# A change to a kernel

A Trainium2 kernel in Tile. Each change is traced through the code before it is run; then its result is given, and at the end why.

## The inputs

From the reference program:

~~~python
D_MODEL = 1024
BATCH = 1
SEQ = 1024
DEPTH = 1
DEC_BATCH = 1
DEC_SEQ = 64
PAST_LEN = 1024
CHUNK = 64
N_PREV_CHUNKS = 8
BAND_PAST = N_PREV_CHUNKS * CHUNK
BAND = BAND_PAST + CHUNK
HEAD_DIM = 64
H_A = 8
H_B = 8
WIDTH_A = H_A * HEAD_DIM
WIDTH_B = H_B * HEAD_DIM
MIX_WIDTH = WIDTH_A + WIDTH_B
IN_COLS = 3 * WIDTH_A + 3 * WIDTH_B + H_B
REL_CLIP = 128
Q_BLOCK = 128
N_MEM = 256
H_M = 4
HEAD_DIM_M = D_MODEL // H_M
D_FF = 2816
CONV_W = 3
EPS = 1e-6
kernel_name = "hybrid_chunk_band_fox_stream_step"
_drawn_inputs = setup_inputs
def setup_inputs(seed: int = 0) -> dict:
    key = jax.random.key(seed)
    ks = jax.random.split(key, 32)
    f32 = jnp.float32
    L = DEPTH
    la = min(BAND_PAST, PAST_LEN)
    def nrm(k, shape, scale=1.0):
        return jax.random.normal(k, shape, f32) * scale
    def gain(k, shape):
        return 1.0 + 0.1 * nrm(k, shape)
    return {
        'x_prompt': nrm(ks[0], (BATCH, SEQ, D_MODEL)),
        'x_sample': nrm(ks[1], (DEC_BATCH, DEC_SEQ, D_MODEL)),
        'cache_a_k': nrm(ks[2], (L, DEC_BATCH, la, H_A, HEAD_DIM)),
        'cache_a_v': nrm(ks[3], (L, DEC_BATCH, la, H_A, HEAD_DIM)),
        'cache_b_k': nrm(ks[4], (L, DEC_BATCH, PAST_LEN, H_B, HEAD_DIM)),
        'cache_b_v': nrm(ks[5], (L, DEC_BATCH, PAST_LEN, H_B, HEAD_DIM)),
        'cache_b_logf': jax.nn.log_sigmoid(3.0 + nrm(ks[6], (L, DEC_BATCH, PAST_LEN, H_B))),
        'cache_mem_k': nrm(ks[7], (L, DEC_BATCH, N_MEM, H_M, HEAD_DIM_M)),
        'cache_mem_v': nrm(ks[8], (L, DEC_BATCH, N_MEM, H_M, HEAD_DIM_M)),
        'state_conv': nrm(ks[9], (L, DEC_BATCH, CONV_W - 1, D_FF)),
        'mem_prompt': nrm(ks[10], (BATCH, N_MEM, D_MODEL)),
        'w_in': nrm(ks[11], (L, D_MODEL, IN_COLS), D_MODEL ** -0.5),
        'b_f': 3.0 + 0.1 * nrm(ks[12], (L, H_B)),
        'g_qa': gain(ks[13], (L, HEAD_DIM)),
        'g_ka': gain(ks[14], (L, HEAD_DIM)),
        'rel_bias': nrm(ks[15], (L, H_A, 2 * REL_CLIP + 1), 0.1),
        'g_qb': gain(ks[16], (L, HEAD_DIM)),
        'g_kb': gain(ks[17], (L, HEAD_DIM)),
        'w_o': nrm(ks[18], (L, MIX_WIDTH, D_MODEL), MIX_WIDTH ** -0.5),
        'g_norm1': gain(ks[19], (L, D_MODEL)),
        'g_norm2': gain(ks[20], (L, D_MODEL)),
        'g_mem': gain(ks[21], (L, D_MODEL)),
        'w_mq': nrm(ks[22], (L, D_MODEL, D_MODEL), D_MODEL ** -0.5),
        'w_mkv': nrm(ks[23], (L, D_MODEL, 2 * D_MODEL), D_MODEL ** -0.5),
        'g_mq': gain(ks[24], (L, HEAD_DIM_M)),
        'g_mk': gain(ks[25], (L, HEAD_DIM_M)),
        'w_mo': nrm(ks[26], (L, D_MODEL, D_MODEL), D_MODEL ** -0.5),
        'g_norm3': gain(ks[27], (L, D_MODEL)),
        'w_up': nrm(ks[28], (L, D_MODEL, 2 * D_FF), D_MODEL ** -0.5),
        'w_conv': nrm(ks[29], (L, CONV_W, D_FF), CONV_W ** -0.5),
        'b_conv': nrm(ks[30], (L, D_FF), 0.02),
        'w_down': nrm(ks[31], (L, D_FF, D_MODEL), D_FF ** -0.5),
    }
def setup_inputs(seed=0):
    import zlib
    import numpy as np
    out = dict(_drawn_inputs(seed))
    spreads = {}
    factors = {'cache_b_logf': 2.864,
     'g_qa': 7.228,
     'rel_bias': 8.0,
     'g_norm2': 4.99,
     'g_mq': 4.36,
     'b_conv': 5.477}
    for name, (base, spread) in spreads.items():
        noise = np.random.default_rng([zlib.crc32(name.encode()), seed]).standard_normal(out[name].shape)
        drawn = base * np.exp(spread * noise) if base else spread * noise
        out[name] = __import__('jax').numpy.asarray(drawn.astype(out[name].dtype))
    for name, factor in factors.items():
        out[name] = (out[name] * factor).astype(out[name].dtype)
    return out
~~~

## The kernel

This version passes the check below. Parts that the changes do not touch are left out, as marked.

~~~python
from contextlib import ExitStack
import concourse.bass as bass
import concourse.tile as tile
from concourse import mybir
from concourse._compat import with_exitstack
F32 = mybir.dt.float32
F32R = mybir.dt.float32r
ACT = mybir.ActivationFunctionType
ALU = mybir.AluOpType
AX = mybir.AxisListType
PSUM = bass.MemoryType.PSUM
DRAM = bass.MemoryType.DRAM
P = 128
T = 1024
S = 64
N = T + S
D = 1024
KT = 8
NT = T // P
NF = 22
PAIRS = (0, 1, 2, 3, 4, 5, 6, 7)
SAMPLES = (4, 7, 5, 6, 0, 1, 3, 2)
SLOW = 7
LEFT = (0, 0, 0, 15)
PER = (4, 8, 9, 12, 6, 5, 6, 0, 0)
STAGE, MIXES = 4, 8
EPS = 1e-6
NEG = -1e30
# ... lines 29 to 34 stand in the diff
    act, dve, pool, pe = nc.scalar, nc.vector, nc.gpsimd, nc.tensor
    def f32(ap):
        return ap.bitcast(F32)
    act.preload_act_table_set("natural_log_exp_and_others")
    const = ctx.enter_context(tc.tile_pool(name="const", bufs=1, side="left"))
    dram = ctx.enter_context(tc.tile_pool(name="dram", bufs=1, space=DRAM))
# ... lines 41 to 44 left out
    gcol = const.tile([P, 4, KT], F32, name="gcol")
# ... lines 46 to 57 left out
    def rsq(pl, ms, out, n, rows=P):
# ... lines 59 to 61 left out
        act.activation(y, y, ACT.Exp, scale=-0.5)
        dve.tensor_tensor(a, ms, y, op=ALU.mult)
        dve.scalar_tensor_tensor(a, a, -0.5, y, op0=ALU.mult, op1=ALU.mult)
        dve.scalar_tensor_tensor(out, a, 1.5, y, op0=ALU.add, op1=ALU.mult)
    small = ctx.enter_context(tc.tile_pool(name="small", bufs=1, side="left"))
# ... lines 67 to 69 left out
    flog = small.tile([P, 9, 8], F32, name="flog")
    ctok = small.tile([P, NT, 8], F32, name="ctok")
    stok = small.tile([P, 4], F32, name="stok")
    msum, rmem, emem = (small.tile([P, 2], F32, name=x) for x in ("msum", "rmem", "emem"))
# ... lines 74 to 80 stand in the diff
    def bank(tag):
        return ps.tile([P, 512], F32, name=tag, bufs=1 if tag in ("tq", "O") else 2)
    left = ExitStack()
    xp = left.enter_context(tc.tile_pool(name="xp", bufs=1, side="left"))
    wp = left.enter_context(tc.tile_pool(name="wp", bufs=1, side="left"))
    x2 = [xp.tile([P, KT, T], F32R, name=f"x{n}") for n in ("hi", "lo")]
    xs = xp.tile([P, KT, 2, S], F32R, name="xs")
    def load_w(p, k):
        nw = 392 if p == 0 else 384
        raw = wp.tile([P, 392], F32, name="wraw", bufs=4)
        nc.sync.dma_start(raw[:, :nw], i["w0"][k] if p == 0 else i["w1"][p - 1, k])
        return raw
    def split_w(p, k, raw):
        nw = 392 if p == 0 else 384
        hi = wp.tile([P, 392], F32R, name="whi", bufs=12)
        lo = wp.tile([P, 392], F32R, name="wlo", bufs=12)
# ... lines 97 to 111 left out
        dve.tensor_scalar(msum, msum, EPS, None, op0=ALU.add)
        rsq(wk, msum, rmem, 2)
        dve.tensor_scalar(emem, msum, EPS, None, op0=ALU.mult)
# ... lines 115 to 119 left out
    def stats_end(t0, t1):
        ms = wk.tile([P, 9], F32, name="ms1", bufs=2)
# ... lines 122 to 128 left out
            raw = f32(wk.tile([P, 4, 2, P], F32R, name=("pth", "ptl")[z], bufs=2)).rearrange("p k a t -> p k (a t)")
# ... lines 130 to 134 left out
        dst = [xs[:, k, a] for a in range(2)] if c == 4 else [a[:, k, c * 256:(c + 1) * 256] for a in x2]
        split_x(*dst, raw[:, k % 4], k)
    def columns(c, z, raw=None):
        raw = raw or load_x(c, z)
# ... lines 139 to 148 left out
        raw = wa.tile([P, T], F32, name="bias", bufs=2)[:, :784].rearrange("p (k c) -> p k c", k=2)
# ... lines 150 to 167 left out
        def __init__(self):
            self.kh = wa.tile([P, 2, 256], F32R, name="kh", bufs=5)
            self.kl = wa.tile([P, 2, 256], F32R, name="kl", bufs=5)
            self.v = wa.tile([P, 2, 2, 2, 64], F32R, name="v", bufs=5)
            self.q = wa.tile([P, 2, 256], F32R, name="q", bufs=2)
    groups = {}
    def squares(src, rows):
        sq = wk.tile([P, 256], F32, name="sq", bufs=2)
# ... lines 176 to 193 left out
    def gained(hi, lo, src, g, rows=slice(0, P)):
        act.activation(hi, src, ACT.Copy, scale=g)
        dve.scalar_tensor_tensor(lo, src[rows], g[rows], f32(hi[rows]), op0=ALU.mult, op1=ALU.subtract)
# ... lines 197 to 207 left out
    def place(main, subs):
        for n, f in enumerate(main):
            f()
            for at, g in subs:
                if at == n:
                    g()
# ... lines 214 to 223 left out
        raw = wa.tile([P, 256], F32, name="qkraw", bufs=2)
        act.copy(raw, pj[:, 0:256])
        sq = squares(pj[:, 0:256], P)
# ... lines 227 to 262 left out
        sq = squares(sm[:, 0:256], S)
# ... lines 264 to 286 left out
        act.activation(z, z, ACT.Exp, scale=-1.0)
# ... lines 288 to 299 left out
        for c0 in range(0, 9, 4):
# ... lines 301 to 308 left out
        for n, dst in ((T, negc), (N, negs)):
# ... lines 310 to 344 left out
    mixes = {}
    class Attn:
        def __init__(self, p, g, h):
            self.p, self.g, self.h = p, g, h
            self.lo = max(0, 2 * g - 4) if p < 4 else 0
# ... lines 350 to 369 left out
            sp = ps.tile([P, 2, 512], F32, name="S", bufs=1).rearrange("p a b -> p (a b)")
# ... lines 371 to 403 left out
                hi = wk.tile([P, 4, 2, P], F32R, name="pth", bufs=2)
                lo = wk.tile([P, 4, 2, P], F32R, name="ptl", bufs=2)
# ... lines 406 to 442 left out
    todo, late, turns, ends, extra, held = [], [], [], [], [], []
    def substeps(slow=False):
        sc = todo[0].scores() if todo else []
# ... lines 446 to 449 left out
        first = held[:]
# ... lines 451 to 486 left out
        subs = substeps()
# ... lines 488 to 495 left out
    left = ExitStack()
    mp = left.enter_context(tc.tile_pool(name="mp", bufs=1, side="left"))
    kmd = dram.tile([4, 2, P, 256], F32, name="kmd")
    vmd = dram.tile([2, P, T], F32, name="vmd")
    mem = [mp.tile([P, KT, 256], F32R, name=f"m{n}") for n in ("hi", "lo")]
# ... lines 501 to 503 left out
        raw = wk.tile([P, N], F32, name="s", bufs=4)[:, :1024].rearrange("p (k t) -> p k t", k=4)
# ... lines 505 to 508 left out
        raw = mp.tile([P, 4, 256], F32, name="mwraw", bufs=2)
# ... lines 510 to 512 left out
        raw = wraw[n, y // 2][:, 2 * (y % 2):2 * (y % 2) + 2]
        hi = mp.tile([P, 2, 256], F32R, name="mwhi", bufs=6)
        lo = mp.tile([P, 2, 256], F32R, name="mwlo", bufs=6)
# ... lines 516 to 532 left out
        rows_ = slice(t * P, (t + 1) * P)
# ... lines 534 to 537 left out
            sq = wk.tile([P, 256], F32, name="sq", bufs=2)
# ... lines 539 to 556 left out
    class Sample:
        def __init__(self, p):
            self.p = p
            self.ctx = 512 if p < 4 else T
            self.nc = self.ctx // 512
            self.ck, self.cv = (i["cak"], i["cav"]) if p < 4 else (i["cbk"], i["cbv"])
# ... lines 563 to 624 left out
            sp = ps.tile([P, 2, 512], F32, name="S", bufs=1)
# ... lines 626 to 650 left out
            hi = wk.tile([P, 4, 2, P], F32R, name="pth", bufs=2)[:, :, c % 2]
            lo = wk.tile([P, 4, 2, P], F32R, name="ptl", bufs=2)[:, :, c % 2]
# ... lines 653 to 657 left out
        def sum(self, c):
            last = c == self.nc
            if c == 0:
                self.op = ps.tile([P, 2, P], F32, name="O", bufs=1).rearrange("p a b -> p (a b)")
            rows_, n = (S, 1) if last else (P, 4)
# ... lines 663 to 668 left out
                t = wk.tile([P, 64], F32, name="st", bufs=2)
# ... lines 670 to 674 left out
        def out(self):
            tq = bank("PT").rearrange("p (a b) -> p a b", a=4)
# ... lines 677 to 680 left out
    line = []
# ... lines 682 to 710 left out
    assert not (todo or late or turns or ends)
    heads.close()
    rest = ExitStack()
    mq = rest.enter_context(tc.tile_pool(name="mq", bufs=1, side="right"))
    smix = mq.tile([P, 8, S], F32, name="smix")
# ... lines 716 to 725 stand in the diff
        def fetch(self):
            while len(self.raws) < 3 and self.n + len(self.raws) < len(srcs):
                raw = self.pl.tile([P, 4, P], F32, name="raw", bufs=3)
                nc.sync.dma_start(raw, srcs[self.n + len(self.raws)])
                self.raws.append(raw)
        def upto(self, n):
            while self.n < min(n, len(srcs)):
                raw = self.raws.pop(0)
# ... lines 734 to 748 stand in the diff
                pe.matmul(out()[:, :cn], w[a][:, k % 4], x[b][k][:, c0:c0 + cn], start=k == 0 and n == 0, stop=k == KT - 1 and n == 2)
            if end and k % 4 == 3:
                stream.done(j + k // 4)
        return [lambda k=k: piece(k) for k in range(KT)]
# ... lines 753 to 759 stand in the diff
            return self.t
    mixr = []
    first = [Product(2 * m, mixr, c, c == 2) for m, c in ((0, 0), (0, 1))]
    def parts(pl, name):
        return [[pl.tile([P, N + 4], F32R, name=f"{name}{x}{k}")[:, :N] for k in range(KT)] for x in range(2)]
# ... lines 765 to 774 stand in the diff
        raws = {}
        def load_mix(k):
            raws[k] = stage.tile([P, T], F32, name="mraw", bufs=STAGE)
            nc.sync.dma_start(raws[k], mixd[k])
        def split_mix(k):
            act.copy(mixr[0][k][:, 0:T], raws[k])
            dve.tensor_tensor(mixr[1][k][:, 0:T], raws[k], f32(mixr[0][k][:, 0:T]), op=ALU.subtract)
# ... lines 782 to 787 left out
        return ha, [lambda k=k: split_load(k) for k in range(KT)], x
    old, mixes_todo, ha = [], [], None
    todo = first[:]
    for x in range(len(samples) + 1):
        if not line and ha is None:
            ha, mixes_todo, early_x = open_left()
        cur = samples[x] if x < len(samples) else None
        nxt = samples[x + 1] if x + 1 < len(samples) else None
# ... lines 796 to 802 left out
        subs = new[:1] + old[:1] + new[1:2] + old[1:2] + new[2:3] + old[2:-1] + new[3:] + fin[:1] + old[-1:] + fin[1:]
# ... lines 804 to 817 left out
    for k in range(KT):
        act.copy(mixr[0][k][:, T:N], smix[:, k])
        dve.tensor_tensor(mixr[1][k][:, T:N], smix[:, k], f32(mixr[0][k][:, T:N]), op=ALU.subtract)
    rest.close()
    right.close()
    x1d = dram.tile([8, P, N], F32, name="x1d")
    xd = dram.tile([8, P, N], F32, name="x2d")
    hb = ctx.enter_context(tc.tile_pool(name="hb", bufs=1, side="right"))
# ... lines 826 to 838 stand in the diff
        r = deferred[:]
        deferred.clear()
        return r
    def project(j, x, order, firsts, res, out, nxt, gi, accs, after):
        acc = [row(tag) for tag in accs]
        for n, (m, c) in enumerate(order):
            c0, cn = CHUNKS[c]
            xr = row("qhi", 768)
            xr, xo = xr[:, 0:cn], xr[:, 384:384 + cn]
            if firsts and n == 0:
                xr = early_x
            else:
                nc.sync.dma_start(xr, res[m, :, c0:c0 + cn])
            if n < len(firsts):
                g = firsts[n]
            else:
                g = Product(j + 2 * m, x, c, c == 2, "PT" if firsts and n < 4 else "pj")
            yield g
            g = g.t[:, :cn]
            dve.tensor_tensor(xo, g, xr, op=ALU.add)
            nc.sync.dma_start(out[m, :, c0:c0 + cn], xo)
            hi, lo = (nxt[z][m][:, c0:c0 + cn] for z in range(2))
            act.activation(hi, xo, ACT.Copy, scale=gcol[:, gi, m:m + 1])
            dve.scalar_tensor_tensor(lo, xo, gcol[:, gi, m:m + 1], f32(hi), op0=ALU.mult, op1=ALU.subtract)
            if m == 0:
                act.activation(acc[c][:, :cn], xo, ACT.Square, scale=1.0 / 32)
            else:
                sq = row("qlo", cn)
                act.activation(sq, xo, ACT.Square, scale=1.0 / 32)
                pool.tensor_tensor(acc[c][:, :cn], acc[c][:, :cn], sq, op=ALU.add)
            if m == KT - 1:
                deferred.append((4, lambda c=c: after(c, acc[c])))
# ... lines 871 to 877 stand in the diff
        for t in range(3):
            rows = min(P, cn - t * P)
            pe.matmul(st[:rows, t], acc[:, t * P:t * P + rows], ones[:, 0:2], start=True, stop=True)
            dve.tensor_scalar(e2[:rows, 3 * c + t:3 * c + t + 1], st[:rows, t, 0:1], EPS, EPS, op0=ALU.add, op1=ALU.mult)
    for n, g in enumerate(project(0, mixr, ORDER, first, i["xT"], x1d, h2, 1, ("kSh", "kSl", "vSh"), after_o)):
        if n > 1 or g in todo:
            place(g.pieces, take())
# ... lines 885 to 891 stand in the diff
            return (kmd if what[1] == "P" else i["cmk"])[h].rearrange("d p t -> p d t")
        return (vmd if what[1] == "P" else i["cmv"])[:, :, h * 256:(h + 1) * 256].rearrange("b p d -> p b d")
    def load_kv(h, what):
        kvraw[h, what] = f32(tmp("kvraw", [P, 2, 256]))
        nc.sync.dma_start(kvraw[h, what], kv_src(h, what))
    def split_kv(h, what):
        raw = kvraw.pop((h, what))
        kv[h, what] = [tmp(what + x, [P, 2, 256]) for x in "hl"]
        act.copy(kv[h, what][0], raw)
        pool.tensor_tensor(kv[h, what][1], raw, f32(kv[h, what][0]), op=ALU.subtract)
    class Mem:
        def __init__(self, h, c):
            self.h, self.c = h, c
            self.c0, self.cn = CHUNKS[c]
            self.rows = [min(P, self.cn - t * P) for t in range(3)]
            self.parts = [(0, 384, "P")] if c < 2 else [(0, 256, "P"), (256, 320, "S")]
        def query(self):
# ... lines 909 to 912 left out
            for d in range(2):
                g = Product(16 + 4 * h + 2 * d, h2, self.c, self.c == 2)
                def end(d=d, g=g):
# ... lines 916 to 924 left out
        def norm(self):
            st = bank("PT").rearrange("p (t z) -> p t z", z=2)
            ms = pl.tile([P, 3], F32, name="ms", bufs=2)
# ... lines 928 to 939 left out
                self.sp = ps.tile([P, 2, 512], F32, name="S", bufs=1)
# ... lines 941 to 962 left out
        def turn(self, t):
# ... lines 964 to 969 left out
            if t == 2:
                for b in range(2):
                    act.copy(self.p2[0][:, b, :cn], self.pts[b][:, :cn])
                    dve.tensor_tensor(self.p2[1][:, b, :cn], self.pts[b][:, :cn], f32(self.p2[0][:, b, :cn]), op=ALU.subtract)
        def value(self, d):
            op = bank(("O", "tq")[d])
            for a0, a1, which in self.parts:
                v = kv[self.h, "v" + which]
                n = 0
                for b in range(2):
# ... lines 980 to 988 stand in the diff
            r += [(0, lambda: v.value(0)), (1, lambda: v.value(1))]
        if u:
            r += [(2, lambda: u.score(0)), (4, lambda: u.score(1)), (5, u.norm), (6, lambda: u.score(2)),
                  (8, lambda: u.soft(0)), (8, lambda: u.soft(1)), (9, lambda: u.soft(2)),
                  (11, lambda: u.turn(0)), (12, lambda: u.turn(1)), (13, lambda: u.turn(2))]
        return r
    mems = [Mem(h, c) for h in range(4) for c in range(3)]
    KINDS = ("kP", "vP", "kS", "vS")
# ... lines 997 to 999 left out
    for n, u in enumerate(mems):
        h, c = u.h, u.c
        a, b = (mems[n - 1] if n else None), (mems[n - 2] if n > 1 else None)
        subs = attending(a, b) + take()
        def move(h, what):
            split_kv(h, what)
            x = kinds.index((h, what)) + 2
            if x < len(kinds):
                load_kv(*kinds[x])
        if c == 0:
            subs.append((8, lambda: move(h, "kP")))
        elif c == 1:
            subs += [(5, lambda: move(h, "vP")), (14, lambda: move(h, "kS"))]
# ... lines 1013 to 1087 stand in the diff
            for j in range(1, 3):
# ... lines 1089 to 1132 stand in the diff
def in_order(tc):
    last = {}
    for ins in list(tc.nc.cur_bb.bb.instructions):
        engine = str(ins.engine).split(".")[-1]
        if ins.outs and engine in last:
            out = getattr(ins.outs[0], "bass_ap", None)
            if out is not None and f"{engine} {out.tensor.name.rpartition('_')[0]}" in ORDERED:
                tc.add_manual_dep(ins, last[engine], mybir.DependencyInfo(
                    mybir.DependencyClass.NoSync, mybir.DependencyReason.DATA), reason="order")
        last[engine] = ins.name
# ... lines 1143 to 1146 left out
def _pack(x):
# ... lines 1148 to 1152 left out
    parts = []
# ... lines 1154 to 1186 left out
    cv = r["conv"].transpose(1, 0, 2).reshape(2816, 4).T
# ... lines 1188 to 1199 left out
    return tuple(np.ascontiguousarray(v) for v in out)
# ... lines 1201 to 1211 left out
    for name, shape in _OUTS.items():
# ... lines 1213 to 1217 left out
~~~

## The check

Each version is built for the chip and then run in the instruction-level simulator with its race detector on. The run must end, and the outputs must be finite and agree with the reference within bounds. A version can fail by a data race, a semaphore race, a deadlock, NaN or inf, wrong values, a read of memory that it has not written, or a refusal by the build. The simulator fills memory that was never written with NaN and refuses most reads of bytes that still belong to an earlier tile. Tile gives a tile its slot at its first write; tiles of one tag take their slots in the order in which the code first writes them, while other ready work may be reordered; a deadlock over slots is found when the kernel is built.

## Change 1, to the kernel above

~~~diff
--- before.py
+++ after.py
@@ -29,6 +29,9 @@
 BIG = 3e38
 SPLIT = ((0, 0), (0, 1), (1, 0))
 CHUNKS = ((0, 384), (384, 384), (768, 320))
+H, Q = N // 2, N // 4
+ROWS = (0, 4, 1, 5, 2, 6, 3, 7)
+NG = NF // 2
 @with_exitstack
 def hybrid_step(ctx: ExitStack, tc: tile.TileContext, i: dict, o: dict):
     nc = tc.nc
@@ -74,7 +77,8 @@
     dve.memset(flog, 0.0)
     dve.memset(ssq, 1.0)
     right = ExitStack()
-    ps = ctx.enter_context(tc.tile_pool(name="ps", bufs=1, space=PSUM))
+    banks = ExitStack()
+    ps = banks.enter_context(tc.tile_pool(name="ps", bufs=1, space=PSUM))
     wk = right.enter_context(tc.tile_pool(name="wk", bufs=1, side="right"))
     heads = ExitStack()
     wa = heads.enter_context(tc.tile_pool(name="wa", bufs=1, side="right"))
@@ -716,10 +720,9 @@
     samples = [Sample(p) for p in SAMPLES]
     samples[0].load()
     step(0, [samples[0].prep, lambda: samples[0].splitk(0)])
-    late_left = ExitStack()
+    late_left, mixes = ExitStack(), ExitStack()
     stream = None
-    srcs = [i[n][m][:, 4 * c:4 * c + 4] for n, nm in (("w_o", 8), ("w_mq", 8), ("w_mo", 8)) for m in range(nm) for c in range(2)]
-    srcs += [i["w_up"][m][:, 4 * c:4 * c + 4] for f in range(NF) for m in (f, NF + f) for c in range(2)]
+    srcs = [i[n][m][:, 4 * c:4 * c + 4] for n, ms in (("w_o", range(8)), ("w_mq", range(8)), ("w_mo", ROWS), ("w_mo", ROWS)) for m in ms for c in range(2)]
     class Stream:
         def __init__(self, pl):
             self.pl, self.raws, self.tiles, self.n = pl, [], {}, 0
@@ -734,15 +737,15 @@
                 hi = self.pl.tile([P, 4, P], F32R, name="hi", bufs=4)
                 lo = self.pl.tile([P, 4, P], F32R, name="lo", bufs=4)
                 act.copy(hi, raw)
-                pool.tensor_tensor(lo, raw, f32(hi), op=ALU.subtract)
+                (dve if self.n >= 48 else pool).tensor_tensor(lo, raw, f32(hi), op=ALU.subtract)
                 self.tiles[self.n] = hi, lo
                 self.n += 1
                 self.fetch()
         def done(self, j):
             self.tiles.pop(j)
             self.upto(j + 5)
-    def gemm(out, j, x, c, end):
-        c0, cn = CHUNKS[c]
+    def gemm(out, j, x, chunk, end):
+        c0, cn = chunk
         def piece(k):
             w = stream.tiles[j + k // 4]
             for n, (a, b) in enumerate(SPLIT):
@@ -753,7 +756,7 @@
     class Product:
         def __init__(self, j, x, c, end, tag="pj"):
             self.tag, self.t = tag, None
-            self.pieces = gemm(self.out, j, x, c, end)
+            self.pieces = gemm(self.out, j, x, CHUNKS[c] if isinstance(c, int) else c, end)
         def out(self):
             if self.t is None:
                 self.t = bank(self.tag)
@@ -765,10 +768,10 @@
     def open_left():
         nonlocal stream
         left.close()
-        ha = late_left.enter_context(tc.tile_pool(name="ha", bufs=1, side="left"))
         stream = Stream(late_left.enter_context(tc.tile_pool(name="wr", bufs=1, side="left")))
         x = late_left.enter_context(tc.tile_pool(name="x0", bufs=1, side="left")).tile([P, 384], F32, name="x0")
         nc.sync.dma_start(x, i["xT"][0, :, 0:384])
+        ha = mixes.enter_context(tc.tile_pool(name="ha", bufs=1, side="left"))
         stage = rest.enter_context(tc.tile_pool(name="stage", bufs=1, side="left"))
         mixr.extend(parts(ha, "a"))
         stream.fetch()
@@ -826,13 +829,15 @@
     pl = ctx.enter_context(tc.tile_pool(name="pl", bufs=1, side="right"))
     ones = hb.tile([P, P], F32, name="ones")
     dve.memset(ones, 1.0)
-    def wide():
-        return [[t[:, k] for k in range(KT)] for t in (hb.tile([P, KT, N], F32R, name=x) for x in ("hhi", "hlo"))]
+    queries = ExitStack()
+    hq = queries.enter_context(tc.tile_pool(name="hq", bufs=1, side="right"))
     BUFS = {"qhi": 2, "qlo": 2, "kvraw": 2, "s": 3}
     def tmp(tag, shape):
+        if tag in ("vSh", "vSl"):
+            return pl.tile([P, 2, Q], F32R, name=tag)[:, :, :shape[2]]
         return pl.tile(shape, F32R, name=tag, bufs=BUFS.get(tag, 1))
     def row(tag, n=384):
-        shape = [P, 2, 384] if tag in ("qhi", "qlo") else [P, 2, 256]
+        shape = [P, 2, 384] if tag in ("qhi", "qlo", "sq", "pth", "ptl") else [P, 2, Q if tag in ("vSh", "vSl") else 256]
         return f32(tmp(tag, shape)).rearrange("p a b -> p (a b)")[:, :n]
     deferred = []
     def take():
@@ -871,7 +876,7 @@
     ORDER = [(0, 0), (0, 1), (1, 0), (0, 2), (1, 1), (1, 2)] + [(m, c) for m in range(2, 8) for c in range(3)]
     e2 = hb.tile([P, 9], F32, name="e2")
     dve.memset(e2, 1.0)
-    h2 = wide()
+    h2 = [[t[:, k] for k in range(KT)] for t in (hq.tile([P, KT, N], F32R, name=x) for x in ("hhi", "hlo"))]
     def after_o(c, acc):
         c0, cn = CHUNKS[c]
         st = bank("PT").rearrange("p (t z) -> p t z", z=2)
@@ -885,7 +890,14 @@
     gq = hb.tile([P, 2], F32, name="gq")
     nc.sync.dma_start(gq, i["g_mq"])
     dve.tensor_scalar(gq, gq, 1.0 / 16, None, op0=ALU.mult)
-    oT = parts(ha, "a")
+    mixes.close()
+    halves_ = ExitStack()
+    fp = late_left.enter_context(tc.tile_pool(name="fp", bufs=1, side="left", reuse_waits="tile"))
+    gp_ = halves_.enter_context(tc.tile_pool(name="gp", bufs=1, side="left", reuse_waits="tile"))
+    def half_row(n, dt=F32R):
+        return fp.tile([P, H], dt, name=f"f{n}")[:, :H]
+    oT = [[[half_row(8 * p + k) if z == 0 else gp_.tile([P, H], F32R, name=f"g{8 * p + k}")[:, :H] for k in range(KT)] for p in range(2)]
+          for z in range(2)]
     kv, kvraw = {}, {}
     def kv_src(h, what):
         if what[0] == "k":
@@ -980,9 +992,12 @@
                     for x, y in SPLIT:
                         pe.matmul(op[:, a0:a1], v[x][:, b, d * P:(d + 1) * P], self.p2[y][:, b, a0:a1], start=n == 0, stop=n == 5)
                         n += 1
-            dst = [oT[z][2 * self.h + d][:, self.c0:self.c0 + self.cn] for z in range(2)]
-            act.copy(dst[0], op[:, :self.cn])
-            dve.tensor_tensor(dst[1], op[:, :self.cn], f32(dst[0]), op=ALU.subtract)
+            for z in range(2):
+                a, b = max(self.c0, z * H), min(self.c0 + self.cn, z * H + H)
+                if a < b:
+                    hi, lo = (oT[z][x][2 * self.h + d][:, a - z * H:b - z * H] for x in range(2))
+                    act.copy(hi, op[:, a - self.c0:b - self.c0])
+                    dve.tensor_tensor(lo, op[:, a - self.c0:b - self.c0], f32(hi), op=ALU.subtract)
     def attending(u, v):
         r = []
         if v:
@@ -1013,75 +1028,227 @@
         else:
             subs.append((8, lambda: move(h, "vS")))
         place(u.query(), subs)
-    h3 = wide()
-    norms = {}
-    def after_mo(c, acc):
-        cn = CHUNKS[c][1]
-        st = bank("PT")[:, :cn]
-        pe.matmul(st, ones, acc[:, :cn], start=True, stop=True)
-        ms, y, a = row("qlo", 768), row("qlo", 768), None
-        ms, y, a = ms[:, 0:cn], ms[:, 384:384 + cn], y[:, 0:cn]
-        dve.tensor_scalar(ms, st, EPS, None, op0=ALU.add)
-        act.activation(y, ms, ACT.Ln)
+    queries.close()
+    hr = ctx.enter_context(tc.tile_pool(name="hr", bufs=1, side="right"))
+    PLACES = ("11", "21", "12", "22")
+    def wide_rows(b, p, dt=F32R):
+        return hr.tile([P, 4, H], dt, name=f"h{b}{p}")
+    h3 = {b: [wide_rows(b, p) for p in range(2)] for b in PLACES[:2]}
+    accs, rs = [None, None], [None, None]
+    g3 = [gcol[:, 2, m:m + 1] for m in range(KT)]
+    def halves(ap):
+        return ap.rearrange("p (z q) -> p z q", z=2)
+    def both(w):
+        return w[:, :, :Q]
+    def like(ap, src):
+        return ap if len(src.shape) == 2 else halves(ap)
+    def long_row(tag):
+        return row(tag, 768)[:, :H]
+    def evict_mo(m, z, q0, q1, src, x):
+        x = x[:, q0:q1]
+        dve.tensor_tensor(like(x, src), src, like(x, src), op=ALU.add)
+        nc.sync.dma_start(xd[m, :, z * H + q0:z * H + q1], x)
+        if m == ROWS[0]:
+            if accs[z] is None:
+                accs[z] = long_row(("sq", "pth")[z])
+            act.activation(accs[z][:, q0:q1], x, ACT.Square, scale=1.0 / 32)
+        else:
+            sq = long_row("qlo")[:, :q1 - q0]
+            act.activation(sq, x, ACT.Square, scale=1.0 / 32)
+            pool.tensor_tensor(accs[z][:, q0:q1], accs[z][:, q0:q1], sq, op=ALU.add)
+    def two_parts(hi, lo, t, e=None):
+        act.copy(hi, t)
+        (e or dve).tensor_tensor(lo, t, f32(hi), op=ALU.subtract)
+    def gained_parts(m, hi, lo, x):
+        act.activation(hi, x, ACT.Copy, scale=g3[m])
+        dve.scalar_tensor_tensor(lo, x, g3[m], f32(hi), op0=ALU.mult, op1=ALU.subtract)
+    def quarter_of(b, j):
+        return h3[b][0][:, j], h3[b][1][:, j]
+    last = attending(mems[-1], mems[-2])
+    for w, m in enumerate(ROWS):
+        x = long_row("qhi")
+        nc.sync.dma_start(x, x1d[m, :, 0:H])
+        for q in range(2):
+            n = 2 * w + q
+            g = Product(32 + 2 * w, oT[0], (q * Q, Q), q == 1)
+            subs = [(at - 8 * n, f) for at, f in last if 0 <= at - 8 * n < 8] + take()
+            if n == 2:
+                subs += [(0, lambda: mems[-1].value(0)), (1, lambda: mems[-1].value(1))]
+            place(g.pieces, subs)
+            evict_mo(m, 0, q * Q, q * Q + Q, g.t[:, :Q], x)
+        gained_parts(m, *quarter_of(PLACES[m // 4], m % 4), x)
+    for _, f in take():
+        f()
+    banks.close()
+    ps = ctx.enter_context(tc.tile_pool(name="ps2", bufs=1, space=PSUM, reuse_waits="tile"))
+    class Slots:
+        def __init__(self, makers):
+            self.free = [(m, None) for m in makers]
+        def take(self):
+            make, x = self.free.pop(0)
+            return x if make is None else make()
+        def give(self, x):
+            self.free.append((None, x))
+    wides = Slots([lambda n=n: ps.tile([P, 2, 512], F32, name=f"W{n}") for n in range(4)])
+    def norm3(z):
+        w = wides.take()
+        for q in range(2):
+            pe.matmul(w[:, q, :Q], ones, accs[z][:, q * Q:q * Q + Q], start=True, stop=True)
+        a, y = (long_row("qlo") for _ in range(2))
+        rs[z] = long_row(("ptl", "sq")[z])
+        dve.tensor_scalar(halves(a), both(w), EPS, None, op0=ALU.add)
+        act.activation(y, a, ACT.Ln)
         act.activation(y, y, ACT.Exp, scale=-0.5)
-        dve.tensor_tensor(a, ms, y, op=ALU.mult)
+        dve.tensor_tensor(a, a, y, op=ALU.mult)
         dve.scalar_tensor_tensor(a, a, -0.5, y, op0=ALU.mult, op1=ALU.mult)
-        if c == 0:
-            norms[0] = f32(tmp("pth", [P, 2, 384])).rearrange("p a b -> p (a b)")
-            norms[1] = f32(tmp("ptl", [P, 2, 384])).rearrange("p a b -> p (a b)")
-        dve.scalar_tensor_tensor(rstd(c), a, 1.5, y, op0=ALU.add, op1=ALU.mult)
-    def rstd(c, a=0, b=None):
-        cn = CHUNKS[c][1]
-        return norms[c // 2][:, (c % 2) * 384 + a:(c % 2) * 384 + (cn if b is None else b)]
-    last = attending(mems[-1], mems[-2])
-    for n, g in enumerate(project(32, oT, ORDER, [], x1d, xd, h3, 2, ("kPh", "kPl", "kSh"), after_mo)):
-        subs = [(at - 8 * n, f) for at, f in last if 0 <= at - 8 * n < 8] + take()
-        if n == 2:
-            subs += [(0, lambda: mems[-1].value(0)), (1, lambda: mems[-1].value(1))]
-        place(g.pieces, subs)
-    rows_ = [ha.tile([P, N + 4], F32R, name=f"a{x}{k}") for x in range(2) for k in range(KT)]
-    y = [f32(r) for r in rows_[:8]]
-    acts = [[rows_[8 + 2 * b + z][:, :N] for z in range(2)] for b in range(2)]
-    gps = [f32(rows_[12 + b]) for b in range(2)]
-    ts = [f32(rows_[14 + b]) for b in range(2)]
-    cw = pl.tile([P, 2, 384], F32R, name="sq")
-    cw = f32(cw).rearrange("p a b -> p (a b)")
-    cw, cv, sc = (cw[:, a * NF:b * NF].rearrange("p (f j) -> p f j", f=NF) for a, b in ((0, 4), (4, 8), (8, 10)))
+        dve.scalar_tensor_tensor(rs[z], a, 1.5, y, op0=ALU.add, op1=ALU.mult)
+        wides.give(w)
+    CHAIN = {"M1": "X", "M6": "X", "M7": "X", "M4": "X", "M2": "T", "M5": "Z", "M3": "Z"}
+    order = [(n, x) for n in range(NF) for x in ("M1", "M2", "M6", "M5", "M7", "M3", "M4")]
+    def stream_place(tag):
+        return stream.pl.tile([P, 4, P], F32 if tag == "raw" else F32R, name=tag, bufs=3 if tag == "raw" else 4).rearrange("p k c -> p (k c)")
+    def flat(tag):
+        if tag in ("vSh", "vSl"):
+            return pl.tile([P, 2, Q], F32R, name=tag).rearrange("p a b -> p (a b)")[:, :512]
+        return tmp(tag, [P, 2, 256]).rearrange("p a b -> p (a b)")
+    raws = Slots([lambda: f32(flat("kvraw"))] * 2 + [lambda x=x: f32(flat(x)) for x in ("vSh", "vSl")] + [lambda: stream_place("raw")] * 3)
+    parts_ = Slots([lambda x=x: (flat(x + "h"), flat(x + "l")) for x in ("kP", "vP", "kS")]
+                   + [lambda: (stream_place("hi"), stream_place("lo"))] * 4)
+    def quarter(n, q):
+        f = n // 2 + n % 2 * NF
+        return i["w_up"][f + q // 2 * NG][:, q % 2 * 4:q % 2 * 4 + 4].rearrange("p k c -> p (k c)")
+    loads = [(n, q) for n in range(NF) for q in (0, 1, 2, 3)]
+    quarters = {}
+    def load_more():
+        while raws.free and loads:
+            n, q = loads.pop(0)
+            t = quarters[n, q] = raws.take()
+            nc.sync.dma_start(t, quarter(n, q))
+    ops = {}
+    def prepare(g):
+        if g >= len(order):
+            return
+        n, what = order[g]
+        a11, a12, a21, a22 = (quarters.get((n, q)) for q in range(4))
+        src = {"M1": a11, "M2": a12, "M5": a21, "M6": a11, "M7": a21, "M3": a12, "M4": a22}[what]
+        if what == "M6":
+            dve.tensor_tensor(a21, a21, a22, op=ALU.add)
+            dve.tensor_tensor(a11, a21, a11, op=ALU.subtract)
+        if what == "M7":
+            dve.tensor_tensor(a21, a22, a11, op=ALU.subtract)
+        if what == "M3":
+            dve.tensor_tensor(a12, a12, a11, op=ALU.subtract)
+            raws.give(a11)
+        hi, lo = ops[n, what] = parts_.take()
+        two_parts(hi, lo, src)
+        if what in ("M3", "M7", "M4"):
+            raws.give(src)
+        load_more()
+    tsum = {}
+    def right(what, j):
+        if what in ("M1", "M2", "M3", "M5"):
+            return quarter_of({"M1": "11", "M2": "21", "M5": "12", "M3": "22"}[what], j)
+        return tsum[what][j]
+    chains = {}
+    def product(key, what, a, k, rights, begin, end):
+        chain = key, CHAIN[what]
+        if chain not in chains:
+            chains[chain] = wides.take()
+        w = chains[chain]
+        fresh, final = what in ("M1", "M2", "M5"), what in ("M4", "M2", "M3")
+        for z in range(2):
+            for j in range(k):
+                for x, (p, b) in enumerate(SPLIT):
+                    pe.matmul(w[:, z, :Q], a(p, j), rights[j][b][:, z * Q:z * Q + Q],
+                              start=fresh and begin and j == 0 and x == 0, stop=final and end and j == k - 1 and x == 2, skip_group_check=True)
+        return w
+    AHEAD = 5
+    h3.update({b: [wide_rows(b, p) for p in range(2)] for b in PLACES[2:]})
+    told = [half_row(k, F32) for k in range(KT)]
+    tsum["M6"] = [(half_row(8 + j), half_row(12 + j)) for j in range(4)]
+    t12 = {}
+    def t_sums(m, x):
+        j = m % 4
+        if m < 4:
+            t = t12[j] = f32(pl.tile([P, 2, Q], F32R, name=("vSh", "vSl")[j % 2])).rearrange("p a b -> p (a b)")
+            dve.scalar_tensor_tensor(t, x, g3[m], told[j], op0=ALU.mult, op1=ALU.subtract)
+            two_parts(*quarter_of("12", j), t)
+        else:
+            t = t12[j]
+            dve.scalar_tensor_tensor(t, x, g3[m], t, op0=ALU.mult, op1=ALU.subtract)
+            two_parts(*tsum["M6"][j], t)
+            gained_parts(m, *quarter_of("22", j), x)
+            dve.tensor_tensor(told[j], t, told[j], op=ALU.subtract)
+            dve.tensor_tensor(told[4 + j], told[4 + j], t, op=ALU.subtract)
+    for w_, m in enumerate(ROWS):
+        nc.sync.dma_start(told[m], xd[m, :, 0:H])
+        act.mul(told[m], told[m], g3[m])
+    for n, m in enumerate(ROWS):
+        x = long_row("qhi")
+        nc.sync.dma_start(x, x1d[m, :, H:N])
+        w = wides.take()
+        for q in range(2):
+            place(gemm(lambda: w[:, q], 48 + 2 * n, oT[1], (q * Q, Q), q == 1), [])
+            if n == 0 and q == 0:
+                norm3(0)
+        evict_mo(m, 1, 0, H, both(w), x)
+        wides.give(w)
+        t_sums(m, x)
+    load_more()
+    for g in range(3):
+        prepare(g)
+    halves_.close()
+    gr = late_left.enter_context(tc.tile_pool(name="gr", bufs=1, side="left", reuse_waits="tile"))
+    tsum["M7"] = [tuple(gr.tile([P, H], F32R, name=f"t3{j}{p}")[:, :H] for p in range(2)) for j in range(4)]
+    gps, ts = ([gr.tile([P, N + 4], F32, name=f"{x}{z}") for z in range(2)] for x in ("gp", "t"))
+    def t3_parts():
+        for j in range(4):
+            two_parts(*tsum["M7"][j], told[j])
+    def t4_parts():
+        tsum["M4"] = []
+        for j in range(4):
+            lo = row_part("pth") if j == 0 else half_row(3 + j)
+            tsum["M4"].append((half_row(j), lo))
+            two_parts(*tsum["M4"][j], told[4 + j])
+    def row_part(tag):
+        return tmp(tag, [P, 2, 384]).rearrange("p a b -> p (a b)")[:, :H]
+    temps = Slots([lambda x=x: long_row(x) for x in ("qhi", "qhi", "qlo", "qlo")] + [lambda: half_row(7, F32)])
+    cst = f32(tmp("s", [P, 256]))
+    cw, cv, sc = (cst[:, a * NF:b * NF].rearrange("p (f j) -> p f j", f=NF) for a, b in ((0, 4), (4, 8), (8, 10)))
     nc.sync.dma_start(cw, i["conv"])
     nc.sync.dma_start(sc, i["state"])
-    def segments(c):
-        c0, cn = CHUNKS[c]
-        return [(c0, c0 + cn, 2)] if c < 2 else [(c0, T, 2), (T, N, 4)]
-    class Tile:
-        def __init__(self, f):
-            self.f = f
-            self.a = acts[f % 2]
-            self.todo = [(m, c) for m in range(8) for c in range(3)]
-            self.raw = []
-        def load_down(self):
+    ad = dram.tile([NF, P, N], F32, name="ad")
+    SEGMENTS = (((0, H, 2),), ((0, T - H, 2), (T - H, H, 4)))
+    def add(out, w, t, op=ALU.add):
+        dve.tensor_tensor(halves(out), both(w), halves(t), op=op)
+    class Gate:
+        def __init__(self, n):
+            f = n // 2
+            self.f, self.have = (f, f + NG), [0, 0]
+        def into(self, r, z, w, t):
+            gp = gps[r]
+            if self.have[r] == 0:
+                pool.memset(gp[:, 0:2], 0.0)
+                pool.tensor_copy(gp[:, T + 2:T + 4], sc[:, self.f[r]])
+            if t is None:
+                add(gp[:, 2:2 + H], w, rs[0], ALU.mult)
+            elif z == 0:
+                add(gp[:, 2:2 + H], w, t)
+            else:
+                a = 2 + H
+                dve.tensor_tensor(gp[:, a:a + Q], w[:, 0, :Q], t[:, 0:Q], op=ALU.add)
+                dve.tensor_tensor(gp[:, a + Q:T + 2], w[:, 1, 0:T - H - Q], t[:, Q:T - H], op=ALU.add)
+                dve.tensor_tensor(gp[:, T + 4:N + 4], w[:, 1, T - H - Q:Q], t[:, T - H:H], op=ALU.add)
+            self.have[r] += 1
+            if self.have[r] == 2:
+                self.conv(r)
+        def conv(self, r):
+            f, gp, t = self.f[r], gps[r], ts[r]
             for z in range(2):
-                raw = f32(tmp("kvraw", [P, 2, 256])).rearrange("p a b -> p (a b)")
-                nc.sync.dma_start(raw, i["w_down"][self.f, :, z * 512:(z + 1) * 512])
-                self.raw.append(raw)
-        def split_down(self):
-            b = self.f % 2
-            tags = (("kPh", "kPl", "vPh", "vPl"), ("kSh", "kSl", "vSh", "vSl"))[b]
-            self.wd = [[tmp(tags[2 * x + z], [P, 2, 256]).rearrange("p a b -> p (a b)") for z in range(2)] for x in range(2)]
-            for z in range(2):
-                act.copy(self.wd[0][z], self.raw[z])
-                pool.tensor_tensor(self.wd[1][z], self.raw[z], f32(self.wd[0][z]), op=ALU.subtract)
-        def run(self, prev):
-            f = self.f
-            gp, t = gps[f % 2], ts[f % 2]
-            self.load_down()
-            pool.memset(gp[:, 0:2], 0.0)
-            pool.tensor_copy(gp[:, T + 2:T + 4], sc[:, f])
-            for c in range(3):
-                g = Product(48 + 4 * f, h3, c, c == 2)
-                place(g.pieces, [(3, lambda: prev and prev.down(2)), (7, lambda: prev and prev.down(2))] + take())
-                c0 = CHUNKS[c][0]
-                for a, b, sh in segments(c):
-                    dve.tensor_tensor(gp[:, a + sh:b + sh], g.t[:, a - c0:b - c0], rstd(c, a - c0, b - c0), op=ALU.mult)
+                if r == 0 or z:
+                    for a, b, s in SEGMENTS[z]:
+                        dst = gp[:, z * H + a + s:z * H + b + s]
+                        dve.tensor_tensor(dst, dst, rs[z][:, a:b], op=ALU.mult)
             pool.tensor_copy(cv[:, f, 0:2], gp[:, T:T + 2])
             pool.tensor_copy(cv[:, f, 2:4], gp[:, N + 2:N + 4])
             act.activation(t[:, 0:N + 2], gp[:, 0:N + 2], ACT.Identity, scale=cw[:, f, 0:1], bias=cw[:, f, 3:4])
@@ -1089,44 +1256,185 @@
                 dve.scalar_tensor_tensor(t[:, 0:N + 2], gp[:, j:N + 2 + j], cw[:, f, j:j + 1], t[:, 0:N + 2],
                                          op0=ALU.mult, op1=ALU.add)
             act.activation(t[:, 0:N + 2], t[:, 0:N + 2], ACT.Silu)
-            for c in range(3):
-                c0 = CHUNKS[c][0]
-                for a, b, sh in segments(c):
-                    pool.tensor_tensor(t[:, a + sh - 2:b + sh - 2], t[:, a + sh - 2:b + sh - 2], rstd(c, a - c0, b - c0), op=ALU.mult)
-            for c in range(3):
-                c0, cn = CHUNKS[c]
-                g = Product(48 + 4 * f + 2, h3, c, c == 2)
-                place(g.pieces, [(3, lambda: prev and prev.down(2)), (7, lambda: prev and prev.down(2))] + take())
-                r = row("qhi", cn)
-                for a, b, sh in segments(c):
-                    dve.tensor_tensor(r[:, a - c0:b - c0], g.t[:, a - c0:b - c0], t[:, a + sh - 2:b + sh - 2], op=ALU.mult)
-                act.copy(self.a[0][:, c0:c0 + cn], r)
-                pool.tensor_tensor(self.a[1][:, c0:c0 + cn], r, f32(self.a[0][:, c0:c0 + cn]), op=ALU.subtract)
-            self.split_down()
-        def down(self, n):
-            f = self.f
-            for m, c in self.todo[:n]:
-                c0, cn = CHUNKS[c]
-                d = bank(("PT", "O", "PT", "tq")[(m * 3 + c) % 4])
-                for z, (x, w) in enumerate(SPLIT):
-                    pe.matmul(d[:, :cn], self.wd[x][m // 4][:, (m % 4) * P:(m % 4 + 1) * P], self.a[w][:, c0:c0 + cn], start=z == 0, stop=z == 2)
-                dst = y[m][:, c0:c0 + cn]
-                if f == 0:
-                    xr = row("qlo", cn)
-                    nc.sync.dma_start(xr, xd[m, :, c0:c0 + cn])
-                    dve.tensor_tensor(dst, d[:, :cn], xr, op=ALU.add)
-                else:
-                    dve.tensor_tensor(dst, d[:, :cn], dst, op=ALU.add)
-                if f == NF - 1:
-                    nc.sync.dma_start(o["yT"][m, :, c0:c0 + cn], dst)
-            del self.todo[:n]
-    prev = None
-    for f in range(NF):
-        u = Tile(f)
-        u.run(prev)
-        prev = u
-    prev.down(24)
+            for z in range(2):
+                for a, b, s in SEGMENTS[z]:
+                    dst = t[:, z * H + a + s - 2:z * H + b + s - 2]
+                    dve.tensor_tensor(dst, dst, rs[z][:, a:b], op=ALU.mult)
+    gates = [Gate(n) for n in range(0, NF, 2)]
+    kept = {}
+    def value(gate, r, z, w, t):
+        g = ts[r]
+        for a, b, s in SEGMENTS[z]:
+            dst = g[:, z * H + a + s - 2:z * H + b + s - 2]
+            if w is not None:
+                add(dst, w, dst, ALU.mult)
+            else:
+                dve.tensor_tensor(dst, t[:, a:b], dst, op=ALU.mult)
+            nc.sync.dma_start(ad[gate.f[r], :, z * H + a:z * H + b], dst)
+    def finish(n, what, w):
+        gate, is_gate = gates[n // 2], n % 2 == 0
+        if what in ("M1", "M5", "M6"):
+            kept[n, what] = temps.take()
+            act.copy(halves(kept[n, what]), both(w))
+            return
+        r, z, other = {"M2": (0, 0, "M1"), "M7": (1, 1, "M5"), "M3": (0, 1, "M6"), "M4": (1, 0, None)}[what]
+        t = kept.pop((n, other), None)
+        if is_gate:
+            gate.into(r, z, w, t)
+        elif t is None:
+            value(gate, r, z, w, None)
+        else:
+            add(t, w, t)
+            value(gate, r, z, None, t)
+        if t is not None:
+            temps.give(t)
+        if what != "M7":
+            wides.give(chains.pop((n, CHAIN[what])))
+    prepared = 3
+    for g, (n, what) in enumerate(order):
+        hi_lo = ops.pop((n, what))
+        w = product(n, what, lambda p, j: hi_lo[p][:, j * P:(j + 1) * P], 4, [right(what, j) for j in range(4)], True, True)
+        parts_.give(hi_lo)
+        if g == 0:
+            t3_parts()
+            norm3(1)
+            t4_parts()
+        finish(n, what, w)
+        while prepared < min(len(order), g + 1 + AHEAD):
+            prepare(prepared)
+            prepared += 1
     nc.sync.dma_start(o["conv"], cv)
+    DOWN = ("M2", "M1", "M5", "M3", "M6", "M7", "M4")
+    steps = [(what, f) for what in DOWN for f in range(NG)]
+    rights_ = Slots([lambda n=n: (half_row(n), half_row(n + 1)) for n in (8, 10)] + [lambda: (row_part("qhi"), row_part("qhi"))])
+    tall = [gp.rearrange("p (z c) -> p z c", z=2)[:, z, :H] for gp in gps + ts for z in range(2)]
+    tall += [half_row(n, F32) for n in range(8)]
+    def y_of(m, z):
+        return tall[m + 8 * z]
+    freed = [wide_rows(b, p, F32)[:, j] for b in ("11", "21", "12", "22") for p in range(2) for j in range(4)]
+    freed += [half_row(n, F32) for n in range(12, 16)] + [gr.tile([P, H], F32, name=f"t3{j}{p}")[:, :H] for j in range(4) for p in range(2)]
+    acts = {b: freed[NG * x:NG * x + NG] for x, b in enumerate(("B21", "B11", "B12", "B22"))}
+    LOADS_B = {"M2": "B21", "M1": "B11", "M5": "B12", "M3": "B22"}
+    def load_b(what, f):
+        if what in LOADS_B:
+            b = LOADS_B[what]
+            z = (int(b[2]) - 1) * H
+            nc.sync.dma_start(acts[b][f], ad[f + (int(b[1]) - 1) * NG, :, z:z + H])
+    sums = [row("qlo", 768)[:, :512], row("qlo", 768)[:, :512]] + [row(x, 768)[:, :512] for x in ("pth", "ptl", "sq")]
+    sums += [f32(flat(x)) for x in ("vSh", "vSl", "vPh", "vPl", "kSh", "kSl")]
+    raws = Slots([lambda: f32(flat("kvraw"))] * 2 + [lambda: stream_place("raw")] * 3)
+    parts_ = Slots([lambda: (stream_place("hi"), stream_place("lo"))] * 4 + [lambda: (flat("kPh"), flat("kPl"))])
+    NEEDS = {"M2": ("A12",), "M1": ("A11",), "M5": ("A21", "A22"), "M3": ("A11", "A12"), "M6": (), "M7": ("A22",), "M4": ("A22",)}
+    loads = [(s, a) for s, (what, f) in enumerate(steps) for a in NEEDS[what]]
+    downs = {}
+    def load_a():
+        while loads:
+            s, a = loads[0]
+            f = steps[s][1]
+            if a == "A21":
+                t = sums[f]
+            elif raws.free:
+                t = raws.take()
+            else:
+                break
+            loads.pop(0)
+            downs[s, a] = t
+            r, c = int(a[1]) - 1, int(a[2]) - 1
+            nc.sync.dma_start(t, i["w_down"][f + c * NG, :, r * 512:r * 512 + 512])
+    down_ops = {}
+    def prepare_down(s):
+        if s >= len(steps):
+            return
+        what, f = steps[s]
+        S = sums[f]
+        a = {x: downs.pop((s, x)) for x in NEEDS[what]}
+        b11, b12, b21, b22_ = (acts[b][f] for b in ("B11", "B12", "B21", "B22"))
+        if what == "M5":
+            dve.tensor_tensor(S, S, a["A22"], op=ALU.add)
+            dve.tensor_tensor(b12, b12, b11, op=ALU.subtract)
+        if what == "M3":
+            dve.tensor_tensor(S, S, a["A11"], op=ALU.subtract)
+            dve.tensor_tensor(a["A12"], a["A12"], S, op=ALU.subtract)
+        if what == "M6":
+            dve.tensor_tensor(b22_, b22_, b12, op=ALU.subtract)
+        if what == "M7":
+            dve.tensor_tensor(a["A22"], a["A22"], S, op=ALU.subtract)
+            dve.tensor_tensor(b11, b22_, b11, op=ALU.subtract)
+        if what == "M4":
+            dve.tensor_tensor(b21, b21, b22_, op=ALU.subtract)
+        left = {"M2": "A12", "M1": "A11", "M3": "A12", "M7": "A22", "M4": "A22"}.get(what)
+        left = a[left] if left else S
+        right = {"M2": b21, "M1": b11, "M5": b12, "M3": b22_, "M6": b22_, "M7": b11, "M4": b21}[what]
+        la, ra = parts_.take(), rights_.take()
+        two_parts(*la, left)
+        two_parts(*ra, right)
+        down_ops[s] = la, ra
+        for x in NEEDS[what]:
+            if x != "A21":
+                raws.give(a[x])
+    def finish_down(what, m, w):
+        k, z = {"M2": (m, 0), "M1": (m, 0), "M5": (m + 4, 1), "M3": (m, 1), "M6": (m, 1), "M7": (m + 4, 1), "M4": (m + 4, 0)}[what]
+        dst = y_of(k, z)
+        if what == "M1":
+            p = y_of(m + 4, 0)
+            act.copy(halves(p), both(w))
+            later.extend([lambda: pool.tensor_tensor(y_of(m, 1), y_of(m, 1), p, op=ALU.add),
+                          lambda: pool.tensor_tensor(y_of(m + 4, 1), y_of(m + 4, 1), p, op=ALU.add)])
+            later.extend([lambda q=q: residual(m, q) for q in range(2)])
+        add(dst, w, dst)
+        if what in ("M1", "M6", "M7", "M4"):
+            nc.sync.dma_start(o["yT"][k, :, z * H:z * H + H], dst)
+    def residual(m, q):
+        c = slice(q * Q, q * Q + Q)
+        nc.sync.dma_start(early_x[:, :Q], xd[m + 4, :, c])
+        pool.tensor_tensor(y_of(m + 4, 0)[:, c], y_of(m + 4, 0)[:, c], early_x[:, :Q], op=ALU.add)
+    later = []
+    for f in range(NG):
+        load_b("M2", f)
+    load_a()
+    for s in range(2):
+        prepare_down(s)
+        load_a()
+    for m in range(8):
+        for z in range(2):
+            if m < 4 or z:
+                nc.sync.dma_start(y_of(m, z), xd[m, :, z * H:z * H + H])
+    ws = [wides.take() for _ in range(4)]
+    for m in range(4):
+        chains.update({(m, c): ws[m] for c in "XTZ"})
+    opening = {"M2", "M1", "M5", "M6"}
+    closing = {"M2", "M1", "M3", "M4"}
+    for s, (what, f) in enumerate(steps):
+        if f < NG - 1:
+            prepare_down(s + 2)
+            load_a()
+            nxt = DOWN.index(what) + 1
+            if nxt < len(DOWN):
+                load_b(DOWN[nxt], f)
+                if f == NG - 2:
+                    load_b(DOWN[nxt], NG - 1)
+        if f == NG - 1:
+            continue
+        for m in range(4):
+            for x in ((s,) if f < NG - 2 else (s, s + 1)):
+                la, ra = down_ops[x]
+                first, final = steps[x][1] == 0, steps[x][1] == NG - 1
+                for z in range(2):
+                    for y, (p, b) in enumerate(SPLIT):
+                        pe.matmul(ws[m][:, z, :Q], la[p][:, m * P:(m + 1) * P], ra[b][:, z * Q:z * Q + Q],
+                                  start=first and y == 0 and what in opening, stop=final and y == 2 and what in closing, skip_group_check=True)
+            if f == NG - 2:
+                finish_down(what, m, ws[m])
+        for x in ((s,) if f < NG - 2 else (s, s + 1)):
+            la, ra = down_ops.pop(x)
+            parts_.give(la)
+            rights_.give(ra)
+        if f == NG - 2:
+            prepare_down(s + 3)
+            load_a()
+        if later:
+            later.pop(0)()
+    assert not later
     late_left.close()
     in_order(tc)
 ORDERED = {"Activation xhi", "Pool xhi", "DVE xlo", "Activation whi", "DVE wlo", "Pool wlo", "SP wraw", "DVE v"}
~~~

### Trace

1. Hunks in order.
   - Constants H=544, Q=272, ROWS, NG=11.
   - The first PSUM pool moves to `banks`; `mixes` becomes an ExitStack.
   - `srcs` is now w_o, w_mq and w_mo twice (64 tiles); the `lo` splits from 48 go to DVE.
   - `gemm` takes a chunk pair. Pool `ha` moves to `mixes`.
   - Pool `hq` holds h2; tags vSh/vSl grow to [P,2,Q] and rows sq/pth/ptl to 384.
   - Pools `fp` (f0..15) and `gp_` (g0..15) hold `oT`, split by column half; `value` writes both halves.
   - The tail is replaced: half-width w_mo, PSUM W0..3, a seven-product scheme for w_up with `ad` in DRAM, and the same scheme for w_down with `tall`, `freed`, `rights_`, `parts_`.

2. Stack order of the pools. Right: hb, pl, hq; `queries.close()` pops hq, then hr opens. Left: wr, x0, ha, stage; `rest.close()` and `mixes.close()` pop stage and ha, then fp and gp open; `halves_.close()` pops gp before gr. Each close takes the top pool.

3. Stream indices. The first w_mo pass uses `32 + 2 * w`, the second `48 + 2 * n`; both lists follow ROWS, so 32..47 and 48..63 match. `done(j)` calls `upto(j + 5)`: tiles j+1..j+4 live, four buffers. `upto` is capped at len(srcs)=64.

4. Do `told` (f0..7) and `tsum["M6"]` (f8..15) overwrite `oT` rows still being read in the second pass? `oT[z][p][k]` puts z==0 in fp and z==1 in gp_. The second pass reads oT[1], hence g0..15. The fp rows were last read in the first pass, so this closes.

5. Attention left over. Chunk 1's `value` runs inside product n=0; product n=1 reads columns 272..544, which need it. Chunk 2's `value` runs at n=2 and feeds columns 768 and up, in oT[1] only. The internals of `norm`, `soft` and `turn` are left out, so whether one of them takes tag "sq" after `accs[0]` cannot be read here.

6. PSUM: W0..3 are two banks each, eight in all, opened after `banks.close()`. `bank` has no later caller. One w_up product block holds X, T, Z: T is given at M2, Z at M3, X at M4. At g=0 `norm3(1)` takes one beside X, at most two. Accumulation reads in mid-group (`act.copy(halves(kept...), both(w))`) are synchronised reads, which the Trainium skill's PSUM page allows on hardware, and the matmuls of `product` carry `skip_group_check=True`; each z is its own bank, so one start does not clear the other.

7. Algebra for w_up. M6 makes a21=A21+A22 and a11=that−A11. M7 makes A22−S2=A11−A21. M3 makes A12−S2. Right sides: "12"=B12−B11, M6=B22−T1, told[j]=T2−B11, told[4+j]=B21−T2. X after M4 is P1+P6+P7−P4=C21; M7 plus kept M5 gives C22; M3 plus kept M6 gives C12; M1 kept plus M2 gives C11. All four hold.

8. `t4_parts` slots. j=0 writes f0 and pth and reads told[4]; j=1 writes f1 and f4, told[4] already read; j=3 writes f3 and f6 and reads told[7]; f7 becomes a temp later. `accs[1]` in pth is read by `norm3(1)` just before. No cycle.

9. Segment widths in `into`: gp 546..818, 818..1026 (208), 1028..1092 (64); the sources are 272, 208 and 64 wide. gp has 1092 columns. Fits.

10. w_down operand counts. `rights_` has 3 entries, steps s, s+1, s+2 are held; at f=9 the steps 9, 10, 11 are held, then 12 is prepared after two are given back. `tall` has 8+8=16 rows. `later` receives 16 entries at M1's end and drains over M5 and M3, before M6 finishes. Fine.

11. The B rows: `freed = [wide_rows(b, p, F32)[:, j] for b in ("11", "21", "12", "22") for p in range(2) for j in range(4)]`. The count is 32+4+8=44=4*11. How many tiles are these? `wide_rows` executes `hr.tile([P, 4, H], dt, name=f"h{b}{p}")`, and it stands inside the comprehension, so it is called for every j. Earlier `h3` called it once per (b, p). Here freed[0], freed[1], freed[2], freed[3] are four separate tiles of tag h110, each a whole [P,4,544] tile, of which one quarter is used. Pool hr has bufs=1 and no `bufs=` is passed, so tag h110 has one slot.

12. Could the four be live one after another? `acts["B21"]` is freed[0:11]. The code writes them in `for f in range(NG): load_b("M2", f)`: freed[0], then freed[1], and so on. freed[0] is b21 for f=0. It is read at M2 f=0 (step 0) and again at M4 f=0 (step 66): `dve.tensor_tensor(b21, b21, b22_, op=ALU.subtract)` and `two_parts(*ra, right)`. So its slot is released only after step 66's split. The DMA into freed[1] needs that release, and freed[2] and freed[3] queue behind it.

13. Can step 66 run without freed[1..3]? Its `ra` comes from `rights_`, a FIFO of three objects: step s gets object s mod 3, so step 66 gets object 0. Step 3 wrote object 0 from b21 of f=3, freed[3], also tag h110; PE read it afterwards. Step 66's write to the same tile must follow step 3's write and matmuls. Step 3 needs freed[3]'s load, which needs the slot, which needs step 66. That is a cycle, and reordering independent work cannot break it, because every edge is data, reuse of one tile, or the slot.

14. Does `reuse_waits` or another buffer help? `hr` is opened as `bufs=1` with no other option. The other h tags repeat the pattern (freed[4..7] on h111 are B21 f=4..7). The `f32` rows 12..15 and the t3 rows are one tile per name and are sound. Had the slots been shared silently, the rows would overwrite each other; the allocator waits instead.

15. Weighing. The stream, PSUM and algebra checks close. The unseen `sq` use in `turn`/`soft` stays only possible. The four tiles on one slot per h tag make a wait cycle on every schedule, already at the second B21 load. The build should find that slot deadlock before any value is computed.

Verdict before the run: it deadlocks (chance of passing: 4 in 100).

### Result

The version deadlocked.

~~~text
DeadlockException: Deadlock detected!
Tile h110_19935 (needed by I-19990, InstDMACopy from kernel.py::1322) is waiting for a slot of tag 'h110' (without tag= or offset=, a tile's tag is its name) of pool 'hr' (bufs=1); all of that tag's slots are held by h110_19934.
Tile h111_19939 (needed by I-19994, InstDMACopy from kernel.py::1322) is waiting for a slot of tag 'h111' (without tag= or offset=, a tile's tag is its name) of pool 'hr' (bufs=1); all of that tag's slots are held by h111_19938.
Tile h210_19943 (needed by I-19998, InstDMACopy from kernel.py::1322) is waiting for a slot of tag 'h210' (without tag= or offset=, a tile's tag is its name) of pool 'hr' (bufs=1); all of that tag's slots are held by h210_19942.
Tile h211_19947 (needed by I-20113, InstDMACopy from kernel.py::1322) is waiting for a slot of tag 'h211' (without tag= or offset=, a tile's tag is its name) of pool 'hr' (bufs=1); all of that tag's slots are held by h211_19946.
Tile h120_19951 (needed by I-20233, InstDMACopy from kernel.py::1322) is waiting for a slot of tag 'h120' (without tag= or offset=, a tile's tag is its name) of pool 'hr' (bufs=1); all of that tag's slots are held by h120_19950.
Tile h121_19955 (needed by I-20324, InstDMACopy from kernel.py::1322) is waiting for a slot of tag 'h121' (without tag= or offset=, a tile's tag is its name) of pool 'hr' (bufs=1); all of that tag's slots are held by h121_19954.
Tile h220_19959 (needed by I-20478, InstDMACopy from kernel.py::1322) is waiting for a slot of tag 'h220' (without tag= or offset=, a tile's tag is its name) of pool 'hr' (bufs=1); all of that tag's slots are held by h220_19958.
Tile h221_19963 (needed by I-20602, InstDMACopy from kernel.py::1322) is waiting for a slot of tag 'h221' (without tag= or offset=, a tile's tag is its name) of pool 'hr' (bufs=1); all of that tag's slots are held by h221_19962.
If the tiles on a line above must be live at the same time, raise bufs= for their tag or give some of them another tag.
[cut]
~~~

## Trying a fix

Steps 11 to 13 found it: `h110_19935`, which I-19990 would write, waits for `h110_19934`, and seven other `h` tags do likewise before the cut. The repair must make one tile per tag and slice four rows, so `wide_rows` moves out of the `j` loop.

~~~diff
--- before.py
+++ after.py
@@ -1312,5 +1312,6 @@
     def y_of(m, z):
         return tall[m + 8 * z]
-    freed = [wide_rows(b, p, F32)[:, j] for b in ("11", "21", "12", "22") for p in range(2) for j in range(4)]
+    wides_b = [wide_rows(b, p, F32) for b in ("11", "21", "12", "22") for p in range(2)]
+    freed = [w[:, j] for w in wides_b for j in range(4)]
     freed += [half_row(n, F32) for n in range(12, 16)] + [gr.tile([P, H], F32, name=f"t3{j}{p}")[:, :H] for j in range(4) for p in range(2)]
     acts = {b: freed[NG * x:NG * x + NG] for x, b in enumerate(("B21", "B11", "B12", "B22"))}
~~~

Eight tiles now fill the eight `hr` slots, each after the last w_up read of its `h3` predecessor; 32 + 4 + 8 still gives 44 rows. No space is added. The `rights_`, `sums`, `tall` and `raws` counts close, and the w_down products agree with the seven-product scheme on paper. The main risk is a fault behind the deadlock: the message is cut, no value has yet been computed, and left-out lines cannot be checked. Chance of passing: 77 in 100.

The patched version passed the check.

The run confirms that one tile per tag, cut into four rows, frees the build of the deadlock and gives outputs within bounds; the patched version was not run on a chip. The patch cures the fault and gives up nothing of the change: the 44 rows and both product schemes stay. The printed lines show no second place: the `t3` and `half_row` comprehensions make one tile per name. The message also names a larger `bufs=` or another tag, each of which would reserve more slots. The risk forecast behind the deadlock did not appear.

## Why change 1 failed

A tile takes its slot at its first write and holds it until its last access, since Tile's release of a tile depends on all of its accessors. Tiles of one tag in a pool with `bufs=1`, where no `bufs=` is passed for the tile, can therefore follow one another, but cannot be live together. Before the change, `wide` made `hhi` and `hlo` once per call, and its slices over `k` allocated nothing.

On a chip. The build stops while the instructions are being ordered, so no program exists and nothing reaches a chip.

The trace in hindsight. Steps 11 to 13 decided it: the call inside the comprehension, the second use of freed[0] in step 66, and the `rights_` object shared with step 3. The counts in those steps hold on recount.

Step 14 is false in one phrase: "`bufs=1` with no other option"; the line also has `side="right"`, which changes nothing in the argument.

Step 5 left open, on left-out lines, whether `norm`, `soft` or `turn` takes tag "sq" after `accs[0]`. The patched version keeps those lines and passed, so the simulator met no fault there. The stream, PSUM and algebra steps name no fault, and the patched version keeps their lines too.

To carry over. When a loop or a comprehension slices the result of a helper that allocates a tile, count how often the helper is called. If more tiles of one tag must be live together than the tag has slots, one of them waits for a slot that is never released.
